# A change to a kernel

A Trainium2 kernel in Tile. Each change is traced through the code before it is run; then its result is given, and at the end why.

## The inputs

From the reference program:

~~~python
D_MODEL = 1024
BATCH = 1
SEQ = 256
DEPTH = 2
N_MIXERS = 2
RET_HEADS = 4
RET_QK_DIM = D_MODEL // RET_HEADS
RET_V_DIM = 2 * RET_QK_DIM
RET_CHUNK = 128
RET_IN_DIM = 2 * RET_HEADS * RET_QK_DIM + 2 * RET_HEADS * RET_V_DIM
NSA_HEADS = 16
NSA_GROUPS = 4
NSA_HPG = NSA_HEADS // NSA_GROUPS
NSA_HEAD_DIM = D_MODEL // NSA_HEADS
NSA_KV_DIM = NSA_GROUPS * NSA_HEAD_DIM
NSA_IN_DIM = D_MODEL + 6 * NSA_KV_DIM + 3 * NSA_HEADS
CMP_BLOCK = 32
CMP_STRIDE = 16
CMP_HIDDEN = 256
SEL_BLOCK = 64
SEL_TOP = 16
WINDOW = 512
Q_BLOCK = 128
FORCED_SCORE = 1e4
INVALID_SCORE = -1.0
D_FF = 2816
FFN_RES = 0.5
DN_ALPHA = (2 * DEPTH) ** 0.25
DN_BETA = (8 * DEPTH) ** -0.25
LN_EPS = 1e-5
GN_EPS = 1e-6
NEG_INF = -1e30
ADA_GAIN = 0.1
N_RET_LAYERS = (DEPTH + 1) // 2
N_NSA_LAYERS = DEPTH // 2
kernel_name = 'hybrid_retention_nsa_macaron_deepnorm'
_drawn_inputs = setup_inputs
def setup_inputs(seed: int = 0) -> dict:
    key = jax.random.key(seed)
    ks = jax.random.split(key, 20)
    def w(k, shape, fan_in, gain=1.0):
        return jax.random.normal(k, shape, jnp.float32) * (gain * fan_in ** -0.5)
    D = D_MODEL
    dh = NSA_HEAD_DIM
    return {
        'x': jax.random.normal(ks[0], (BATCH, SEQ, D), jnp.float32),
        'c': jax.random.normal(ks[1], (BATCH, D), jnp.float32),
        'ada_w': w(ks[2], (DEPTH, D, 9 * D), D, ADA_GAIN),
        'ada_b': 0.01 * jax.random.normal(ks[3], (DEPTH, 9 * D), jnp.float32),
        'ln_g': 1.0 + 0.02 * jax.random.normal(ks[4], (DEPTH, 3, D), jnp.float32),
        'ln_b': 0.02 * jax.random.normal(ks[5], (DEPTH, 3, D), jnp.float32),
        'ffn_w_in': w(ks[6], (DEPTH, 2, D, 2 * D_FF), D),
        'ffn_w_out': w(ks[7], (DEPTH, 2, D_FF, D), D_FF, DN_BETA),
        'ret_w_in': w(ks[8], (N_RET_LAYERS, D, RET_IN_DIM), D),
        'ret_w_out': w(ks[9], (N_RET_LAYERS, RET_HEADS * RET_V_DIM, D), RET_HEADS * RET_V_DIM, DN_BETA),
        'nsa_w_in': w(ks[10], (N_NSA_LAYERS, D, NSA_IN_DIM), D),
        'nsa_w_out': w(ks[11], (N_NSA_LAYERS, D, D), D, DN_BETA),
        'nsa_pe_k': 0.1 * jax.random.normal(ks[12], (N_NSA_LAYERS, CMP_BLOCK, dh), jnp.float32),
        'nsa_pe_v': 0.1 * jax.random.normal(ks[13], (N_NSA_LAYERS, CMP_BLOCK, dh), jnp.float32),
        'nsa_ck_w1': w(ks[14], (N_NSA_LAYERS, CMP_BLOCK * dh, CMP_HIDDEN), CMP_BLOCK * dh),
        'nsa_ck_w2': w(ks[15], (N_NSA_LAYERS, CMP_HIDDEN, dh), CMP_HIDDEN),
        'nsa_cv_w1': w(ks[16], (N_NSA_LAYERS, CMP_BLOCK * dh, CMP_HIDDEN), CMP_BLOCK * dh),
        'nsa_cv_w2': w(ks[17], (N_NSA_LAYERS, CMP_HIDDEN, dh), CMP_HIDDEN),
    }
def setup_inputs(seed=0):
    import zlib
    import numpy as np
    out = dict(_drawn_inputs(seed))
    spreads = {}
    factors = {'ada_b': 6.242, 'nsa_pe_k': 8.0, 'nsa_pe_v': 5.138, 'nsa_ck_w1': 3.168, 'nsa_ck_w2': 3.226}
    for name, (base, spread) in spreads.items():
        noise = np.random.default_rng([zlib.crc32(name.encode()), seed]).standard_normal(out[name].shape)
        drawn = base * np.exp(spread * noise) if base else spread * noise
        out[name] = jnp.asarray(drawn.astype(out[name].dtype))
    for name, factor in factors.items():
        out[name] = (out[name] * factor).astype(out[name].dtype)
    return out
~~~

## The kernel

This version passes the check below. Parts that the changes do not touch are left out, as marked.

~~~python
from contextlib import ExitStack
import numpy as np
import concourse.bass as bass
import concourse.tile as tile
from concourse import mybir
from concourse._compat import with_exitstack
F32 = mybir.dt.float32
F32R = mybir.dt.float32r
AF = mybir.ActivationFunctionType
ALU = mybir.AluOpType
AX = mybir.AxisListType
PSUM = bass.MemoryType.PSUM
DRAM = bass.MemoryType.DRAM
P = 128
D = 1024
KT = D // P
SEQ = 256
DFF = 2816
NF = DFF // P
CH = 2048
RH, RQK, RV = 4, 256, 512
NH, NG, DH = 16, 4, 64
HPG = NH // NG
NCMP, CMPB = 15, 32
HID = 256
NEG = -1e30
FAR = 1e33
ALPHA = float((2 * 2) ** 0.25)
# ... lines 29 to 32 left out
AHEAD = 2
FAR_AHEAD = 3
VCOLS = 1536
def stream_plan():
    plan = []
    def ffn(l, f):
        first = l == 0 and f == 0
        done = 0
        for i in range(NF):
            if not (first and i < NHEAD):
                plan.append(("in", l, f, i))
            elif i < KT:
                plan.append(("in0", l, f, i))
            while done < NF // 2 - TAIL and 2 * done + 3 <= i and not (first and i < NHEAD):
                plan.append(("out", l, f, done))
                done += 1
        plan.extend(("out", l, f, j) for j in range(done, NF // 2))
    ffn(0, 0)
    plan += [("rv", 0, 0), ("rv", 0, 1), ("rg", 0, 0), ("rg", 0, 1), ("rq", 0), ("rk", 0), ("rq", 1), ("rk", 1)]
    for h in range(1, RH):
        if h > 1:
            plan += [("rq", h), ("rk", h)]
        plan += [("rv", h, 0), ("rv", h, 1), ("rg", h, 0), ("rg", h, 1), ("ro", 2 * h - 2), ("ro", 2 * h - 1)]
# ... lines 56 to 63 stand in the diff
PLAN = stream_plan()
WHERE = {c: n for n, c in enumerate(PLAN)}
@with_exitstack
def tile_model(ctx, tc, io):
    nc = tc.nc
    V, A, G, T = nc.vector, nc.scalar, nc.gpsimd, nc.tensor
    const = ctx.enter_context(tc.tile_pool(name="const", bufs=1))
    wpool = ctx.enter_context(tc.tile_pool(name="wpool", bufs=2))
    work = ctx.enter_context(tc.tile_pool(name="work", bufs=2))
    psm = ctx.enter_context(tc.tile_pool(name="psm", bufs=4, space=PSUM))
    psy = ctx.enter_context(tc.tile_pool(name="psy", bufs=4, space=PSUM))
    dram = ctx.enter_context(tc.tile_pool(name="dram", bufs=1, space=DRAM))
    def bank(name, pool=None):
        pool = pool or psm
        return pool.tile([P, 512], F32, name=name, tag="y" if pool is psy else "m")
    def t4(name, shape=(P, D), dtype=F32):
        return work.tile(list(shape), dtype, name=name, tag="t4", bufs=7)
    def row_of(src, offset, name):
        r = t4(name)
        nc.sync.dma_start(r, bass.AP(tensor=src.tensor, offset=src.offset + offset, ap=[[0, P], [1, D]]))
        return r
    adab = const.tile([P, 2, 72], F32, name="adab")
    A.dma_start(adab, io["ada_b"])
    mhalf = const.tile([P, 1], F32, name="mhalf")
    G.memset(mhalf, -0.5)
    warm = const.tile([P, 1], F32, name="warm")
    A.activation(warm, mhalf, AF.Silu)
    cb = const.tile([P, D], F32, name="cb")
    nc.sync.dma_start(cb, bass.AP(tensor=io["c"].tensor, offset=io["c"].offset, ap=[[0, P], [1, D]]))
    A.activation(cb, cb, AF.Silu)
# ... lines 94 to 97 left out
    x_dram = [dram.tile([P, 2, D], F32, name=f"x_dram{s}") for s in range(5)]
    r_dram = [dram.tile([3 * KT, P], F32, name=f"r_dram{s}") for s in range(6)]
    def rstd_of(var, eps, name):
        r = work.tile([P, 1], F32, name=name, tag="rstd", bufs=4)
        G.tensor_scalar(r, var, eps, 1.0, op0=ALU.add, op1=ALU.mult)
        G.tensor_tensor(r, r, mhalf, op=ALU.pow)
# ... lines 104 to 110 left out
    ada_at, ada_tiles = [0], []
    def ada_fetch():
        l, m, k = ada_order[ada_at[0]]
        ada_at[0] += 1
        w = wpool.tile([P, D], F32, name="ada_w", tag="ada", bufs=3)
        nc.sync.dma_start(w, io["ada_w"][l, m, k])
        ada_tiles.append((l, m, k, w))
    def ada_run():
        l, m, k, w = ada_tiles.pop(0)
        u = m * KT + k
        V.scalar_tensor_tensor(w, w, 1.0, cb, op0=ALU.mult, op1=ALU.mult, accum_out=mod[:, l, u:u + 1])
# ... lines 122 to 127 left out
    ada_plan = [0, 0, 0, 0]
    def tick(at):
        n0, u0, n1, u1 = ada_plan
        while ada_tiles:
            ada_run()
        if n0 <= at < n1:
            upto = u0 - (u0 - u1) * (at - n0 + 1) // (n1 - n0)
            while ada_at[0] < min(upto, len(ada_order)):
# ... lines 136 to 143 left out
    def to_rows(s, first, n):
        def run():
            ps = bank(f"psr{s}_{first}")
            T.transpose(ps[:n * KT, :P], cols[:, s, first:first + n].rearrange("p a b -> p (a b)"), ident)
            r = work.tile([2 * KT, P], F32, name="rows", tag="rows", bufs=2)
            A.activation(r[:n * KT], ps[:n * KT, :P], AF.Copy)
            later.append([1, lambda: nc.sync.dma_start(r_dram[s][first * KT:(first + n) * KT], r[:n * KT])])
# ... lines 151 to 174 left out
        G.tensor_scalar(g, g, 1.0, rw, op0=ALU.add, op1=ALU.mult)
# ... lines 176 to 181 left out
            raws[n] = wpool.tile([P, CH], F32, name="raw", tag="raw", bufs=3)
            nc.sync.dma_start(raws[n], io["w"][n])
            fetched[0] += 1
    def prefetch(upto, vcols=VCOLS):
        while split[0] <= min(upto, len(PLAN) - 1):
            n = split[0]
            fetch(n)
            raw = raws.pop(n)
            hi = wpool.tile([P, CH], F32R, name="wh", tag="wh", bufs=5)
            lo = wpool.tile([P, CH], F32R, name="wl", tag="wl", bufs=5)
            for a in range(0, CH, CH if n else CH // 2):
                cs = slice(a, a + (CH if n else CH // 2))
                A.activation(hi[:, cs], raw[:, cs], AF.Copy)
            for e, a, b in ((V, 0, vcols), (G, vcols, CH)):
                e.tensor_tensor(lo[:, a:b], raw[:, a:b], hi[:, a:b].bitcast(F32), op=ALU.subtract)
            chunks[n] = (hi, lo)
            split[0] += 1
    def get(key, n=SEQ, ahead=AHEAD, vcols=VCOLS, far=FAR_AHEAD):
        at = WHERE[key]
        prefetch(at + ahead, vcols)
        tick(at)
        if far:
            fetch(split[0] - 1 + far)
        return [x.rearrange("p (k n) -> p k n", n=n) for x in chunks.pop(at)]
# ... lines 206 to 219 left out
    def out_side(y, t, half, w, j, f, first, last):
        (hi, lo), (fh, fl) = w, f
        cs = slice(half * 512, half * 512 + 512)
# ... lines 223 to 227 left out
        G.tensor_scalar(hi, x, 1.0, 0.0, op0=ALU.mult, op1=ALU.add)
        G.tensor_tensor(lo, x, hi.bitcast(F32), op=ALU.subtract)
    def split_psum(hi, lo, ps):
        A.activation(hi, ps, AF.Copy)
        return V.tensor_tensor(lo, ps, hi.bitcast(F32), op=ALU.subtract)
    class Parts:
        def __init__(self, total):
            self.tiles, self.total = {}, total
        def pair(self, j):
            if j not in self.tiles:
                self.tiles[j] = (work.tile([P, 2, SEQ], F32R, name="fh", tag="fh", bufs=5),
                                 work.tile([P, 2, SEQ], F32R, name="fl", tag="fl", bufs=5))
            return self.tiles[j]
        def at(self, i):
            h, l = self.pair(i // 2)
            return h[:, i % 2], l[:, i % 2]
    def banks_y(s):
        return [[bank(f"y{s}_{t}_{h}", psy) for h in range(2)] for t in range(2)]
    def outs(ys, parts, w, i):
        for t in range(2):
            for j in range(2):
                for h in range(2):
                    out_side(ys[t], t, h, w, j, parts.at(i + j), i + j == 0, False)
    def tail(ys, parts, ws, t, mid=None):
# ... lines 252 to 262 left out
    class Norm:
# ... lines 264 to 277 left out
        def half(self, t, h, y):
# ... lines 279 to 282 left out
            cs = slice(h * 512, h * 512 + 512)
# ... lines 284 to 286 left out
        def end(self, t):
# ... lines 288 to 292 left out
            for h in range(2):
                cs = slice(h * 512, h * 512 + 512)
# ... lines 295 to 297 left out
        def turn(self, t, hT, pool=None):
            for q in range(2):
                ps = bank(f"pst{self.s}_{t}_{q}", pool)
                for j in range(4):
                    k = 4 * q + j
                    T.transpose(ps[:, j * P:(j + 1) * P], self.u[t][:, k * P:(k + 1) * P], ident)
                hh, hl = [x[:, 4 * q:4 * q + 4, t * P:(t + 1) * P] for x in hT]
                last = split_psum(hh, hl, ps.rearrange("p (a b) -> p a b", a=4))
            return last
        def post(self, now):
            self.ln = self.ln_rows()
            def run(t):
                x, mv, r = self.x[t], self.mv[t], self.r[t]
                nm = work.tile([P, 1], F32, name="nm", tag="nm", bufs=2)
                G.tensor_scalar(nm, mv[:, 0:1], r, -1.0, op0=ALU.mult, op1=ALU.mult)
                G.tensor_scalar(x, x, r, nm, op0=ALU.mult, op1=ALU.add)
                G.tensor_tensor(x, x, self.ln[0], op=ALU.mult)
                G.tensor_tensor(x, x, self.ln[1], op=ALU.add)
                store = lambda: nc.sync.dma_start(x_dram[self.s][:, t, :], x)
                if now:
                    store()
                else:
                    later.append([2, store])
# ... lines 321 to 325 left out
    class Ffn:
# ... lines 327 to 331 left out
        def enter(self, ctx, hT):
            self.hT = hT
            self.pool = ctx.enter_context(tc.tile_pool(name=f"ffn{self.s}", bufs=2, reuse_waits="tile"))
# ... lines 335 to 342 left out
        def head(self, t, mid=None):
# ... lines 344 to 356 left out
            def turn():
                pt = bank(f"pat{self.s}_{t}")
                for i, sa in enumerate(sas):
                    T.transpose(pt[:, i * P:(i + 1) * P], sa, ident)
                ptv = pt.rearrange("p (a b) -> p a b", b=P)
                for i in range(0, HEAD, 2):
                    n = min(2, HEAD - i)
                    split_psum(*[x[:, :n, t * P:(t + 1) * P] for x in self.parts.pair(i // 2)], ptv[:, i:i + n])
# ... lines 365 to 384 left out
        def tail(self, t, mid=None):
# ... lines 386 to 388 left out
    def start(ffn):
        hh, hl = ffn.hT
        pss = [bank(f"p0_{i}", psm if i < 4 else psy) for i in range(NHEAD)]
        for k in range(KT):
# ... lines 393 to 403 left out
            for a, hs in ((hi, (hh, hl)), (lo, (hh,))):
                for i in range(NHEAD):
                    for u in range(2):
                        ps = pss[i][:, u * SEQ:(u + 1) * SEQ]
                        cs = slice(i * SEQ + u * P, i * SEQ + u * P + P)
# ... lines 409 to 415 left out
    class Retention:
# ... lines 417 to 419 left out
        def enter(self, ctx, hT):
            self.hT = hT
            self.pool = ctx.enter_context(tc.tile_pool(name="ret", bufs=1, reuse_waits="tile"))
# ... lines 423 to 425 left out
        def head(self, t, mid=None):
# ... lines 427 to 464 left out
        def scores(self, h, q, k):
            (qh, ql), (kh, kl) = q, k
            ps = bank(f"ps{h}")
            for j in range(2):
                o = ps[:, 0:SEQ] if j == 0 else ps[:, SEQ:SEQ + P]
                js, qs = slice(j * P, (j + 1) * P), slice(j * P, SEQ)
                for d in range(2):
                    T.matmul(o, kh[:, d, js], qh[:, d, qs], start=d == 0, stop=False)
                    T.matmul(o, kh[:, d, js], ql[:, d, qs], start=False, stop=False)
                    T.matmul(o, kl[:, d, js], qh[:, d, qs], start=False, stop=d == 1)
            s32 = self.pool.tile([P, 384], F32, name="s32", tag="s32")
            sh = self.pool.tile([P, 384], F32R, name="sh", tag="sh")
            sl = self.pool.tile([P, 384], F32R, name="sl", tag="sl")
            V.tensor_tensor(s32[:, :SEQ], ps[:, :SEQ], self.dec[:, h], op=ALU.mult)
            V.tensor_tensor(s32[:, SEQ:], ps[:, SEQ:384], self.dec[:, h, :P], op=ALU.mult)
            A.activation(sh, s32, AF.Copy)
            V.tensor_tensor(sl, s32, sh.bitcast(F32), op=ALU.subtract)
            return sh, sl
        def heads_out(self, h, s, v, sg):
            (vh, vl), turns = v, []
            for t in range(2):
                po = bank(f"po{h}_{t}")
# ... lines 487 to 499 left out
                def turn(t=t, on=on):
                    pt = bank(f"pto{h}_{t}")
                    for j in range(4):
                        T.transpose(pt[:, j * P:(j + 1) * P], on[:, j * P:(j + 1) * P], ident)
                    ptv = pt.rearrange("p (c a b) -> p c a b", c=2, a=2)
                    for c in range(2):
                        fh, fl = [x[:, :, t * P:(t + 1) * P] for x in self.parts.pair(2 * h + c)]
                        split_psum(fh, fl, ptv[:, c])
                turns.append(turn)
            return turns
        def body(self, first, ada):
            nc.sync.dma_start(self.dec, io["decay"])
            ada_plan[:] = [WHERE[("rg", 0, 1)], ada_at[0], WHERE[("rk", 3)], ada]
            w = get(("rg", 0, 1), 512)
            for t in range(2):
                self.rows("rg", 0, 1, self.pg, t, w)
            v = self.values(0, self.pv)
            sg = self.silu(0, self.pg)
            q, k = self.cols("rq", 0), self.cols("rk", 0)
            q1 = self.cols("rq", 1)
            s = self.scores(0, q, k)
            k1 = self.cols("rk", 1)
            turns = self.heads_out(0, s, v, sg)
            q, k = q1, k1
            for h in range(1, RH):
# ... lines 525 to 529 left out
                s = self.scores(h, q, k)
                sg = self.silu(h, self.full("rg", h))
                turns = self.heads_out(h, s, v, sg)
                if h == RH - 1:
                    self.norm = Norm(self.s)
                    self.norm.load_ab()
                if h == 1:
                    self.ys = banks_y(self.s)
                for c in (2 * h - 2, 2 * h - 1):
                    if c < 8 - TAIL:
                        outs(self.ys, self.parts, get(("ro", c), D), 2 * c)
            for f in turns:
                f()
        def tail(self, t, mid=None):
            if t == 0:
                self.wt = [get(("ro", j), D, 0) for j in range(8 - TAIL, 8)]
            tail(self.ys, self.parts, self.wt, t, mid)
    class Sparse:
        def __init__(self, s):
            self.s = s
            self.parts = Parts(8)
        def enter(self, ctx, hT):
            self.hT = hT
            pool = self.pool = ctx.enter_context(tc.tile_pool(name="nsa", bufs=1, reuse_waits="tile"))
            self.c = {}
            for name, shape in (("dist", [P, 2, P]), ("slope", [P, NH]), ("cbias", [P, 2, NH, 16]),
                                ("cmask", [P, 2, 16]), ("pe", [P, 2, 16]), ("w2", [P, 2, 2, DH])):
# ... lines 557 to 559 left out
            gw = t4("gw", (P, KT, 48))
            nc.sync.dma_start(gw, io["gate_w"])
            A.activation(gh, gw, AF.Copy)
            G.tensor_tensor(gl, gw, gh.bitcast(F32), op=ALU.subtract)
        def head(self, t, mid=None):
            if t == 0:
                self.w = [get(("nv", 0), 512, 0), get(("nv", 1), 512, 0), get(("nkc",), ahead=0)]
                self.vals = self.pool.tile([P, 2, 512], F32, name="vals")
                self.kc = self.pool.tile([P, 2, SEQ], F32, name="kc", tag="pT", bufs=3)
            p = bank(f"pnv{t}")
            for c in range(2):
                a_side(p, self.w[c], range(4 * c, 4 * c + 4), t, self.hT)
            A.activation(self.vals[:, t], p, AF.Copy)
            if mid is not None:
                mid()
            p = bank(f"pnkc{t}")
            a_side(p[:, :SEQ], self.w[2], range(KT), t, self.hT)
            A.activation(self.kc[:, t], p[:, :SEQ], AF.Copy)
        def pair(self, key, off=0):
            w = get(key)
            p = bank("p" + "".join(map(str, key)))
            for m in range(2):
                b_side(p[:, m * SEQ:(m + 1) * SEQ], w, m * P, P, self.hT)
            return p
        def gates(self):
            p = bank("pgate")
            b_side(p[:48, :SEQ], self.gw, 0, 48, self.hT)
            ge = self.pool.tile([48, SEQ], F32, name="ge", tag="ge")
            A.activation(ge, p[:48, :SEQ], AF.Exp, scale=-1.0)
            def turn():
                p = bank("pgt")
                for t in range(2):
                    T.transpose(p[:, t * 48:(t + 1) * 48], ge[:, t * P:(t + 1) * P], ident[:48, :48])
                self.gt = self.pool.tile([P, 2, 48], F32, name="gt")
                V.tensor_scalar(self.gt, p[:, :96].rearrange("p (a b) -> p a b", a=2), 1.0, None, op0=ALU.add)
                V.reciprocal(self.gt, self.gt)
            return turn
        def windows(self, n, p):
            pv = p.rearrange("p (m n) -> p m n", m=2)
            tt = t4(f"tt{n}", (P, NG, SEQ))
            for gp in range(2):
                for par in range(2):
                    o = tt[par * 64:par * 64 + 64, gp::2, 0:SEQ - par]
                    i = pv[gp * 64:gp * 64 + 64, :, par:SEQ]
                    if par:
                        A.activation(o, i, AF.Copy)
                    else:
                        V.tensor_copy(o, i)
            bt = t4(f"bt{n}", (P, 16, NG * NCMP))
            bh, bl = [t4(f"b{n}{x}", (P, 16, NG * NCMP), F32R) for x in range(2)]
            for g in range(NG):
                src = tt[:, g, :]
                src = bass.AP(tensor=src.tensor, offset=src.offset, ap=[list(src.ap[0]), [2, 16], [16, NCMP]])
                V.tensor_tensor(bt[:, :, g * NCMP:(g + 1) * NCMP], src,
                                self.c["pe"][:, n, :, None].to_broadcast([P, 16, NCMP]), op=ALU.add)
            A.activation(bh, bt, AF.Copy)
            V.tensor_tensor(bl, bt, bh.bitcast(F32), op=ALU.subtract)
            return bh, bl
        def hidden(self, n, wk, b):
            bh, bl = b
            ph = bank(f"ph{n}")
            o = ph[:60, :HID]
            for c in range(2):
                wh, wl = get((wk, c), HID)
                for k in range(8):
                    kk = 8 * c + k
# ... lines 626 to 646 stand in the diff
            p = bank("pkcmp")
            for m in range(2):
                T.matmul(p[:64, :60], self.c["w2"][:, 0, m], ht[:, m], start=m == 0, stop=m == 1)
            pv = p[:64, :60].rearrange("p (g n) -> p g n", g=NG)
            self.kc12 = kc = [self.pool.tile([P, NG, 16], F32R, name=f"kc{x}") for x in (1, 2)]
            for x in kc:
                G.tensor_scalar(x, ident[:, :NG * 16].rearrange("p (g n) -> p g n", g=NG), 0.0, 0.0, op0=ALU.mult, op1=ALU.add)
            for hf in range(2):
                split_psum(*[x[hf * 64:hf * 64 + 64, :, :NCMP] for x in kc], pv)
        def vals_cmp(self, ht):
            p = bank("pvcmp")
            for g in range(NG):
                for m in range(2):
                    T.matmul(p[:NCMP, g * DH:(g + 1) * DH], ht[:, m, g * NCMP:(g + 1) * NCMP],
                             self.c["w2"][:, 1, m], start=m == 0, stop=m == 1)
            self.vc = self.pool.tile([NCMP, NG, DH], F32, name="vc")
            V.tensor_copy(self.vc, p[:NCMP, :NG * DH].rearrange("p (g n) -> p g n", g=NG))
        def keys(self, p):
            k12 = [self.pool.tile([P, 2, 2, SEQ], F32R, name=f"k{x}", tag=f"k{x}") for x in (1, 2)]
            for br in range(2):
                src = p[br * 64:br * 64 + 64].rearrange("p (g n) -> p g n", g=2)
                split_psum(*[x[0:64, :, br] for x in k12], src)
            for x, e in zip(k12, (A, G)):
                i, o = x[0:64].rearrange("p g b n -> p (g b n)"), x[64:128].rearrange("p g b n -> p (g b n)")
                if e is A:
                    A.activation(o, i.bitcast(F32), AF.Copy)
                else:
                    G.tensor_scalar(o, i.bitcast(F32), 1.0, 0.0, op0=ALU.mult, op1=ALU.add)
# ... lines 675 to 681 stand in the diff
                A.activation(qs[0:64, par::2], src, AF.Copy, scale=DH ** -0.5)
                V.scalar_tensor_tensor(qs[64:128, par::2], src, DH ** -0.5, qs[0:64, par::2].bitcast(F32),
                                       op0=ALU.mult, op1=ALU.subtract)
            return qs
        def group(self, g, qs, k):
            w = lambda name, shape, bufs=2: self.pool.tile(shape, F32, name=name, tag=name, bufs=bufs)
            return dict(g=g, qs=qs, k=k, e=[None, None, None],
                        sums=w("sums", [P, 2, 2, 2, 2]), nmax=w("nmax", [P, 2, 2, 2, 2]),
                        ec=w("ec", [P, 2, HPG, 16]), cm=w("cm", [P, 2, HPG]), cs=w("cs", [P, 2, HPG]))
        def scores(self, a, pr):
            g, e = a["g"], a["e"]
            k1, k2 = [x[:, g % 2] for x in a["k"]]
            dist = self.c["dist"]
            if pr == 0:
                e[0] = t4(f"e{g}_0", (P, HPG, 2, P))
            e[1 + pr] = t4(f"e{g}_{1 + pr}", (P, 2, 2, SEQ))
            for hd in (2 * pr, 2 * pr + 1):
                sl = self.c["slope"][:, g * HPG + hd:g * HPG + hd + 1]
                q = [a["qs"][:, hd, t * P:(t + 1) * P] for t in range(2)]
# ... lines 701 to 709 stand in the diff
                                       x[:, :SEQ].rearrange("p (b n) -> p b n", b=2), op0=ALU.mult, op1=ALU.add)
# ... lines 711 to 759 stand in the diff
                    if todo[n] is None:
                        T.transpose(o[:16], ec[:, t, hd], ident)
                    elif t == 0:
                        T.transpose(o, e[0][:, hd, todo[n][0]], ident)
                    else:
                        br, j = todo[n]
                        T.transpose(o, e[1 + hd // 2][:, hd % 2, br, j * P:(j + 1) * P], ident)
                pT = self.pool.tile([P, 512], F32, name="pT", tag="pT", bufs=3)
                if todo[n] is None:
                    A.activation(pT[:16], pt[:16], AF.Copy)
                    ready.append((self.vc[:, g], pT[:NCMP]))
                else:
# ... lines 772 to 840 stand in the diff
                self.wt = [get(("no", j), D, 0) for j in range(4 - TAIL, 4)]
# ... lines 842 to 848 stand in the diff
    stages[0].enter(inner, h)
    start(stages[0])
    for s, part in enumerate(stages):
        part.body(NHEAD if s == 0 else HEAD, ada_by[s])
        norm = part.norm
        if s == 5:
            for t in range(2):
                part.tail(t, lambda: norm.half(t, 0, part.ys[t]))
                norm.half(t, 1, part.ys[t])
                norm.end(t)
# ... lines 859 to 872 stand in the diff
        inner = ExitStack()
        nxt.enter(inner, h)
        prefetch(at + 3)
        nxt.head(0, lambda: norm.turn(1, h, psy))
        prefetch(at + 4)
        nxt.head(1)
        norm.post(s == 3)
    inner.close()
def blocks(w):
    return w.reshape(-1, P, w.shape[1]).transpose(1, 0, 2)
def chunk(inp, key):
    kind = key[0]
    cat = np.concatenate
    if kind in ("in", "in0", "out"):
        _, l, f, i = key
        if kind == "out":
            return blocks(inp["ffn_w_out"][l, f][2 * i * P:(2 * i + 2) * P])
        w = inp["ffn_w_in"][l, f]
        if kind == "in":
            return blocks(cat([w[:, i * P:(i + 1) * P], w[:, DFF + i * P:DFF + (i + 1) * P]], 1))
        r = w[i * P:(i + 1) * P]
        n = NHEAD * P
        return np.stack([r[:, :n].reshape(P, NHEAD, P), r[:, DFF:DFF + n].reshape(P, NHEAD, P)], 2)
# ... lines 896 to 905 left out
    if kind in ("ck", "cv"):
        return blocks(inp[f"nsa_{kind}_w1"][0][key[1] * 1024:(key[1] + 1) * 1024])
    if kind == "no":
        return blocks(inp["nsa_w_out"][0][2 * key[1] * P:(2 * key[1] + 2) * P])
    w = inp["nsa_w_in"][0]
    kv = [w[:, D + 256 * j:D + 256 * (j + 1)] for j in range(6)]
    if kind == "nkc":
        return blocks(kv[0])
    if kind == "nvc":
        return blocks(kv[1])
    if kind == "nv":
        return blocks(cat([kv[3], kv[5]], 1)[key[1] * 512:(key[1] + 1) * 512])
    if kind == "nq":
# ... lines 919 to 921 left out
def constants():
    f = np.float32
    i = np.arange(P)
    lg = np.log(f(1.0) - np.exp2(f(-5.0) - np.arange(RH, dtype=f)))
    d = np.arange(SEQ)[None, :] - i[:, None]
    decay = np.where(d[:, None, :] >= 0, np.exp(lg[None, :, None] * np.maximum(d, 0)[:, None, :].astype(f)), 0.0)
    decay = (decay * RQK ** -0.5).astype(f)
    far = (P + i[:, None] - i[None, :]).astype(f)
    near = np.where(i[:, None] >= i[None, :], i[:, None] - i[None, :], FAR).astype(f)
    slopes = np.exp2(f(-8.0) * np.arange(1, NH + 1, dtype=f) / f(NH)).astype(f)
    end = np.arange(16) * 16 + CMPB - 1
    t = i[:, None] + P * np.arange(2)[None, :]
    dc = t[:, :, None] - end
    ok = (dc >= 0) & (np.arange(16) < NCMP)
    cbias = np.where(ok[:, :, None, :], -slopes[:, None] * dc[:, :, None, :].astype(f), f(NEG)).astype(f)
    return {
        "ident": np.eye(P, dtype=f),
        "decay": np.ascontiguousarray(decay),
        "dist": np.ascontiguousarray(np.stack([far, near], 1)),
        "slope": np.ascontiguousarray(np.broadcast_to(-slopes, (P, NH))),
        "cbias": np.ascontiguousarray(cbias),
        "cmask": np.ascontiguousarray(ok.astype(f)),
    }
def layout(inp):
    c = np.ascontiguousarray
    x = inp["x"][0]
    out = {
        "x": c(x.reshape(2, P, D).transpose(1, 0, 2)),
        "xT": c(x.T.reshape(KT, P, SEQ).transpose(1, 0, 2)),
        "c": c(inp["c"][0]),
        "ada_w": c(inp["ada_w"].transpose(0, 2, 1).reshape(2, 9, KT, P, D)),
        "ada_b": c(inp["ada_b"].reshape(2, 72, P).transpose(2, 0, 1)),
        "ln_cols": c(np.stack([inp["ln_g"], inp["ln_b"]]).reshape(2, 6, KT, P).transpose(3, 0, 1, 2)),
        "ln_rows": c(np.stack([inp["ln_g"], inp["ln_b"]]).reshape(2, 6, D)),
        "gate_w": c(blocks(inp["nsa_w_in"][0][:, D + 6 * 256:])),
        "pe": c(np.stack([inp["nsa_pe_k"][0], inp["nsa_pe_v"][0]]).reshape(2, 16, P).transpose(2, 0, 1)),
        "w2": c(np.stack([inp["nsa_ck_w2"][0], inp["nsa_cv_w2"][0]]).reshape(2, 2, P, DH).transpose(2, 0, 1, 3)),
    }
    w = np.empty((len(PLAN), P, CH), np.float32)
    for n, key in enumerate(PLAN):
        w[n] = chunk(inp, key).reshape(P, CH)
    out["w"] = w
    out.update(constants())
    return out
def kernel(**inputs):
    import concourse.bacc as bacc
    from concourse.bass_utils import run_bass_kernel_spmd
    arrays = layout({k: np.asarray(v) for k, v in inputs.items()})
    nc = bacc.Bacc("TRN2", target_bir_lowering=False, num_devices=1, dynamic_dma_scratch_size=1024)
    io = {k: nc.dram_tensor(f"in_{k}", a.shape, mybir.dt.from_np(a.dtype), kind="ExternalInput").ap()
# ... lines 972 to 978 stand in the diff
~~~

## The check

Each version is built for the chip and then run in the instruction-level simulator with its race detector on. The run must end, and the outputs must be finite and agree with the reference within bounds. A version can fail by a data race, a semaphore race, a deadlock, NaN or inf, wrong values, a read of memory that it has not written, or a refusal by the build. The simulator fills memory that was never written with NaN and refuses most reads of bytes that still belong to an earlier tile. Tile gives a tile its slot at its first write; tiles of one tag take their slots in the order in which the code first writes them, while other ready work may be reordered; a deadlock over slots is found when the kernel is built.

## Change 1, to the kernel above

~~~diff
--- before.py
+++ after.py
@@ -56,8 +56,8 @@
     plan += [("ro", 6), ("ro", 7)]
     ffn(0, 1)
     ffn(1, 0)
-    plan += [("nv", 0), ("nv", 1), ("nkc",), ("nvc",), ("nk", 0), ("ck", 0), ("ck", 1), ("nq", 0)]
-    plan += [("cv", 0), ("cv", 1), ("nq", 1), ("nk", 1), ("nq", 2), ("nq", 3)]
+    plan += [("nv", 0), ("nv", 1), ("nkc",), ("nvc",), ("nk", 0), ("nq", 0), ("nq", 1)]
+    plan += [("ck", 0), ("ck", 1), ("cv", 0), ("cv", 1), ("nk", 1), ("nq", 2), ("nq", 3)]
     plan += [("no", j) for j in range(4)]
     ffn(1, 1)
     return plan
@@ -626,21 +626,23 @@
                     T.matmul(o, bh[:, kk], wh[:, k], start=kk == 0, stop=False)
                     T.matmul(o, bh[:, kk], wl[:, k], start=False, stop=False)
                     T.matmul(o, bl[:, kk], wh[:, k], start=False, stop=kk == 15)
-            hx = self.pool.tile([60, HID], F32, name="hx", tag="hx")
-            hu = self.pool.tile([60, HID], F32, name="hu", tag="hu")
+            hx = self.pool.tile([60, HID], F32, name="hx", tag="hx", bufs=2)
+            c0 = float(np.sqrt(2.0 / np.pi))
             V.tensor_copy(hx, o)
+            hu = self.pool.tile([60, HID], F32, name="hu", tag="hu", bufs=2)
             G.tensor_tensor(hu, hx, hx, op=ALU.mult)
-            c0 = float(np.sqrt(2.0 / np.pi))
             G.tensor_scalar(hu, hu, 0.044715 * c0, c0, op0=ALU.mult, op1=ALU.add)
             G.tensor_tensor(hu, hu, hx, op=ALU.mult)
-            A.activation(hu, hu, AF.Tanh)
-            V.scalar_tensor_tensor(hx, hu, 1.0, hx, op0=ALU.add, op1=ALU.mult)
+            A.activation(hu, hu, AF.Exp, scale=-2.0)
+            V.tensor_scalar(hu, hu, 1.0, None, op0=ALU.add)
+            V.reciprocal(hu, hu)
+            V.tensor_tensor(hx, hu, hx, op=ALU.mult)
             def turn():
                 p = bank(f"pht{n}")
                 for m in range(2):
                     T.transpose(p[:, m * 60:(m + 1) * 60], hx[:, m * P:(m + 1) * P], ident[:60, :60])
                 ht = self.pool.tile([P, 2, 60], F32, name="ht", tag=f"ht{n}")
-                A.activation(ht, p[:, :120].rearrange("p (a b) -> p a b", a=2), AF.Copy, scale=0.5)
+                A.activation(ht, p[:, :120].rearrange("p (a b) -> p a b", a=2), AF.Copy)
                 return ht
             return turn
         def keys_cmp(self, ht):
@@ -675,7 +677,7 @@
             return k12
         def queries(self, g):
             p = self.pair(("nq", g))
-            qs = t4(f"qs{g}", (P, HPG, SEQ), F32R)
+            qs = wpool.tile([P, HPG, SEQ], F32R, name=f"qs{g}", tag="ada", bufs=3)
             qv = p.rearrange("p (m n) -> p m n", m=2)
             for par in range(2):
                 src = qv[par * 64:par * 64 + 64]
@@ -701,9 +703,6 @@
                 x, y = bank(f"px{g}_{hd}", psy), bank(f"py{g}_{hd}", psy)
                 for n, kk in enumerate((k1, k2)):
                     T.matmul(x[:, :SEQ], q[0], kk[:, :, :P], start=n == 0, stop=n == 1)
-                for t in range(2):
-                    for n in range(2):
-                        T.matmul(x[:, SEQ + 16 * t:SEQ + 16 * t + 16], q[t], self.kc12[n][:, g], start=n == 0, stop=n == 1)
                 for n, kk in enumerate((k1, k2)):
                     T.matmul(y, q[1], kk.rearrange("p b n -> p (b n)"), start=n == 0, stop=n == 1)
                 V.scalar_tensor_tensor(e[0][:, hd], dist[:, 1:2, :].to_broadcast([P, 2, P]), sl,
@@ -711,49 +710,57 @@
                 V.scalar_tensor_tensor(e[1 + pr][:, hd % 2], dist.rearrange("p j n -> p (j n)")[:, None, :]
                                        .to_broadcast([P, 2, SEQ]), sl,
                                        y.rearrange("p (b n) -> p b n", b=2), op0=ALU.mult, op1=ALU.add)
-                V.tensor_tensor(a["ec"][:, :, hd], x[:, SEQ:SEQ + 32].rearrange("p (t n) -> p t n", t=2),
-                                self.c["cbias"][:, :, g * HPG + hd], op=ALU.add)
             hs = slice(2 * pr, 2 * pr + 2)
             V.tensor_reduce(a["nmax"][:, pr, 0], e[0][:, hs], axis=AX.X, op=ALU.max, negate=True)
             V.tensor_reduce(a["nmax"][:, pr, 1], e[1 + pr], axis=AX.X, op=ALU.max, negate=True)
-            if pr == 1:
-                ec, cm = a["ec"], a["cm"]
-                V.tensor_reduce(cm, ec, axis=AX.X, op=ALU.max)
-                ev = ec.rearrange("p a b c -> p (a b) c")
-                G.tensor_tensor(ev, ev, cm.rearrange("p a b -> p (a b)")[:, :, None].to_broadcast([P, 8, 16]),
-                                op=ALU.subtract)
+        def scores_cmp(self, a):
+            g, ec, cm = a["g"], a["ec"], a["cm"]
+            x = bank(f"pxc{g}")
+            for hd in range(HPG):
+                for t in range(2):
+                    o = x[:, (t * HPG + hd) * 16:(t * HPG + hd + 1) * 16]
+                    for n in range(2):
+                        T.matmul(o, a["qs"][:, hd, t * P:(t + 1) * P], self.kc12[n][:, g], start=n == 0, stop=n == 1)
+            V.tensor_tensor(ec, x[:, :P].rearrange("p (t h n) -> p t h n", t=2, h=HPG),
+                            self.c["cbias"][:, :, g * HPG:(g + 1) * HPG], op=ALU.add)
+            V.tensor_reduce(cm, ec, axis=AX.X, op=ALU.max)
+            ev = ec.rearrange("p a b c -> p (a b) c")
+            G.tensor_tensor(ev, ev, cm.rearrange("p a b -> p (a b)")[:, :, None].to_broadcast([P, 8, 16]),
+                            op=ALU.subtract)
+        def gates_of(self, g):
+            return self.gt[:, :, g * 12:(g + 1) * 12].rearrange("p t (h b) -> p t h b", b=3)
+        def exps_cmp(self, a):
+            g, ec, cs = a["g"], a["ec"], a["cs"]
+            A.activation(ec, ec, AF.Exp)
+            V.tensor_reduce(cs, ec, axis=AX.X, op=ALU.add)
+            V.reciprocal(cs, cs)
+            G.tensor_tensor(cs, cs, self.gates_of(g)[:, :, :, 0], op=ALU.mult)
+            for t in range(2):
+                G.tensor_tensor(ec[:, t], ec[:, t], self.c["cmask"][:, t, None, :].to_broadcast([P, HPG, 16]),
+                                op=ALU.mult)
+                G.tensor_tensor(ec[:, t], ec[:, t], cs[:, t, :, None].to_broadcast([P, HPG, 16]), op=ALU.mult)
         def exps(self, a, pr):
-            g, e, nmax, sums, ec, cs = (a[x] for x in ("g", "e", "nmax", "sums", "ec", "cs"))
-            views = [[e[0][:, 2 * pr + h] if t == 0 else e[1 + pr][:, h] for h in range(2)] for t in range(2)]
-            for t in range(2):
-                for h in range(2):
-                    for br in range(2):
-                        x = views[t][h][:, br]
-                        A.activation(x, x, AF.Exp, bias=nmax[:, pr, t, h, br:br + 1],
-                                     accum_out=sums[:, pr, t, h, br:br + 1])
-            gv = self.gt[:, :, g * 12:(g + 1) * 12].rearrange("p t (h b) -> p t h b", b=3)
-            V.reciprocal(sums[:, pr], sums[:, pr])
-            G.tensor_tensor(sums[:, pr], sums[:, pr], gv[:, :, 2 * pr:2 * pr + 2, 1:], op=ALU.mult)
-            for t in range(2):
-                for h in range(2):
-                    for br in range(2):
-                        x = views[t][h][:, br]
-                        G.tensor_scalar(x, x, sums[:, pr, t, h, br:br + 1], 0.0, op0=ALU.mult, op1=ALU.add)
-            if pr == 1:
-                A.activation(ec, ec, AF.Exp)
-                V.tensor_reduce(cs, ec, axis=AX.X, op=ALU.add)
-                V.reciprocal(cs, cs)
-                G.tensor_tensor(cs, cs, gv[:, :, :, 0], op=ALU.mult)
-                for t in range(2):
-                    G.tensor_tensor(ec[:, t], ec[:, t], self.c["cmask"][:, t, None, :].to_broadcast([P, HPG, 16]),
-                                    op=ALU.mult)
-                    G.tensor_tensor(ec[:, t], ec[:, t], cs[:, t, :, None].to_broadcast([P, HPG, 16]), op=ALU.mult)
-        def mix(self, a, t, mid=None):
+            g, e, nmax, sums = (a[x] for x in ("g", "e", "nmax", "sums"))
+            every = [(t, h, br) for t in range(2) for h in range(2) for br in range(2)]
+            view = lambda t, h, br: (e[0][:, 2 * pr + h] if t == 0 else e[1 + pr][:, h])[:, br]
+            def one(t, h, br):
+                x = view(t, h, br)
+                A.activation(x, x, AF.Exp, bias=nmax[:, pr, t, h, br:br + 1], accum_out=sums[:, pr, t, h, br:br + 1])
+                if br == 1 and h == 1:
+                    s = sums[:, pr, t]
+                    V.reciprocal(s, s)
+                    G.tensor_tensor(s, s, self.gates_of(g)[:, t, 2 * pr:2 * pr + 2, 1:], op=ALU.mult)
+                    for i in every:
+                        if i[0] == t:
+                            x = view(*i)
+                            G.tensor_scalar(x, x, sums[:, pr, t, i[1], i[2]:i[2] + 1], 0.0, op0=ALU.mult, op1=ALU.add)
+            return [lambda i=i: one(*i) for i in every]
+        def mix(self, a, t):
             g, e, ec = a["g"], a["e"], a["ec"]
             todo = [(br, j) for j in range(t + 1) for br in range(2)] + [None]
-            po = bank(f"pno{g}_{t}")
             ready = []
-            def turn(n):
+            def turn():
+                n = len(ready)
                 pt = bank(f"ppt{g}_{t}_{n}")
                 for hd in range(HPG):
                     o = pt[:, hd * P:(hd + 1) * P]
@@ -772,69 +779,80 @@
                     br, j = todo[n]
                     A.activation(pT, pt, AF.Copy)
                     ready.append((self.vals[:, j, br * 256 + g * DH:br * 256 + (g + 1) * DH], pT))
-            turn(0)
-            turn(1)
-            if mid is not None:
-                mid()
-            for n in range(len(todo)):
-                T.matmul(po[:64, :], *ready[n], start=n == 0, stop=n == len(todo) - 1)
-                if n + 2 < len(todo):
-                    turn(n + 2)
-            fh, fl = self.parts.pair(g)
-            pov = po[:64].rearrange("p (h n) -> p h n", h=HPG)
-            for par in range(2):
-                o, l = [x[par * 64:par * 64 + 64, :, t * P:(t + 1) * P] for x in (fh, fl)]
-                split_psum(o, l, pov[:, par::2])
+            def begin():
+                turn()
+                turn()
+            def run(between, n_between=2, after=None):
+                po = bank(f"pno{g}_{t}")
+                for n in range(len(todo)):
+                    for _ in range(n_between):
+                        if between:
+                            between.pop(0)()
+                    T.matmul(po[:64, :], *ready[n], start=n == 0, stop=n == len(todo) - 1)
+                    if n + 2 < len(todo):
+                        turn()
+                    elif n + 2 == len(todo) and after is not None:
+                        after()
+                fh, fl = self.parts.pair(g)
+                pov = po[:64].rearrange("p (h n) -> p h n", h=HPG)
+                for par in range(2):
+                    o, l = [x[par * 64:par * 64 + 64, :, t * P:(t + 1) * P] for x in (fh, fl)]
+                    split_psum(o, l, pov[:, par::2])
+            return begin, run
         def body(self, first, ada):
-            ada_plan[:] = [WHERE[("nvc",)], ada_at[0], WHERE[("nq", 1)], ada]
+            ada_plan[:] = [0, 0, 0, 0]
+            pv = self.pair(("nvc",))
             p = bank("pkct")
             for m in range(2):
                 for t in range(2):
                     T.transpose(p[:, m * SEQ + t * P:][:, :P], self.kc[:, t, m * P:(m + 1) * P], ident)
             bk = self.windows(0, p)
-            pv = self.pair(("nvc",))
-            bv = self.windows(1, pv)
             k = self.keys(self.pair(("nk", 0)))
-            hk = self.hidden(0, "ck", bk)
             q0 = self.queries(0)
             gt = self.gates()
-            hk = hk()
-            gt()
-            self.keys_cmp(hk)
             a = self.group(0, q0, k)
             self.scores(a, 0)
-            self.exps(a, 0)
+            gt()
             self.scores(a, 1)
-            self.exps(a, 1)
+            bv = self.windows(1, pv)
+            es = self.exps(a, 0) + self.exps(a, 1)
+            for f in es[:8]:
+                f()
+            q1 = self.queries(1)
+            hk = self.hidden(0, "ck", bk)
+            for f in es[8:]:
+                f()
             hv = self.hidden(1, "cv", bv)
-            q = self.queries(1)
-            hv = hv()
-            for g in (1, 2):
-                b = self.group(g, q, k)
-                def both(pr):
-                    self.scores(b, pr)
-                    if g == 1 and pr == 0:
-                        self.vals_cmp(hv)
-                self.mix(a, 0, lambda: both(0))
-                self.exps(b, 0)
-                self.mix(a, 1, lambda: both(1))
-                self.exps(b, 1)
+            self.keys_cmp(hk())
+            self.scores_cmp(a)
+            self.exps_cmp(a)
+            b = self.group(1, q1, k)
+            self.scores(b, 0)
+            self.vals_cmp(hv())
+            self.scores(b, 1)
+            self.scores_cmp(b)
+            for g in range(4):
+                m0, m1 = self.mix(a, 0), self.mix(a, 1)
+                m0[0]()
+                if g in (1, 2):
+                    b = self.group(g + 1, q, k)
+                    self.scores(b, 0)
+                    self.scores(b, 1)
+                    self.scores_cmp(b)
+                if g < 3:
+                    self.exps_cmp(b)
+                    es = self.exps(b, 0) + self.exps(b, 1)
+                m0[1](es, 2, m1[0])
+                m1[1](es)
                 a = b
-                if g == 1:
+                if g == 0:
                     k = self.keys(self.pair(("nk", 1)))
-                q = self.queries(g + 1)
-            b = self.group(3, q, k)
-            self.scores(b, 0)
-            self.exps(b, 0)
-            self.scores(b, 1)
-            self.exps(b, 1)
-            self.mix(a, 0)
-            self.mix(a, 1)
-            self.norm = Norm(self.s)
-            self.ys = banks_y(self.s)
-            outs(self.ys, self.parts, get(("no", 0), D), 0)
-            self.mix(b, 0)
-            self.mix(b, 1)
+                if g < 2:
+                    q = self.queries(g + 2)
+                if g == 2:
+                    self.norm = Norm(self.s)
+                    self.ys = banks_y(self.s)
+                    outs(self.ys, self.parts, get(("no", 0), D), 0)
             self.norm.load_ab()
         def tail(self, t, mid=None):
             if t == 0:
@@ -842,7 +860,7 @@
             tail(self.ys, self.parts, self.wt, t, mid)
     stages = [Ffn(0), Retention(1), Ffn(2), Ffn(3), Sparse(4), Ffn(5)]
     starts = [None, ("rv", 0, 0), ("in", 0, 1, 0), ("in", 1, 0, 0), ("nv", 0), ("in", 1, 1, 0)]
-    ada_by = [40, 64, 92, 122, 136, 144]
+    ada_by = [40, 70, 106, 144, 144, 144]
     new_h = lambda: tuple(work.tile([P, KT, SEQ], F32R, name=n, tag=n, bufs=1) for n in ("hh", "hl"))
     inner = ExitStack()
     h = new_h()
@@ -859,14 +877,15 @@
             break
         nxt = stages[s + 1]
         at = WHERE[starts[s + 1]]
-        prefetch(at + 1)
+        prefetch(at, 512)
         h = new_h()
         part.tail(0, lambda: norm.half(0, 0, part.ys[0]))
         norm.half(0, 1, part.ys[0])
         norm.end(0)
-        prefetch(at + 2, 512)
+        prefetch(at + 1, 512)
         part.tail(1, lambda: norm.turn(0, h))
         norm.half(1, 0, part.ys[1])
+        prefetch(at + 2, 512)
         norm.half(1, 1, part.ys[1])
         norm.end(1)
         inner.close()
@@ -972,7 +991,7 @@
           for k, a in arrays.items()}
     io["out"] = nc.dram_tensor("out_0", (SEQ, D), F32, kind="ExternalOutput").ap()
     with tile.TileContext(nc) as tc:
-        if True:
+        with tc.manual_schedule(engines=None):
             tile_model(tc, io)
     r = run_bass_kernel_spmd(nc, [{f"in_{k}": a for k, a in arrays.items()}], core_ids=[0])
     return np.asarray(r.results[0]["out_0"]).reshape(1, SEQ, D)
~~~

### Trace

1. The diff, hunk by hunk.
 - `stream_plan`: `nq 0`, `nq 1` move ahead of `ck 0`, `ck 1`; `cv` moves ahead of `nk 1`.
 - `hidden`: tags `hx`, `hu` get `bufs=2`; Tanh becomes Exp(-2u), +1, reciprocal, multiply; the 0.5 scale leaves `ht`.
 - `queries`: `qs` moves from tag `t4` (7) to `wpool` tag `ada` (3).
 - `scores`: compressed scores leave bank `px`; new `scores_cmp` uses one `m` bank; `exps` becomes a list of closures.
 - `mix`: returns `begin` and `run`.
 - `body`: reordered; `ada_plan` zeroed.
 - `ada_by` raised to 144 by stage 3.
 - Stage transition: prefetch points and `vcols` shift.
 - `if True` becomes `tc.manual_schedule(engines=None)`.

2. Plan against use. The order is nv0, nv1, nkc, nvc, nk0, nq0, nq1, ck0, ck1, cv0, cv1, nk1, nq2, nq3, no. `body` gets nvc, nk0, nq0, nq1, ck0, ck1, cv0, cv1, then at g=0 nk1 and nq2, at g=1 nq3, at g=2 no0. The sequences agree, and `layout` fills `w` from the same `PLAN`, so every `chunks.pop(at)` finds its own weights.

3. Gelu arithmetic. 0.5·x·(1+tanh u) equals x/(1+exp(-2u)). `G.tensor_scalar(hu, hu, 0.044715 * c0, c0, ...)` followed by the multiply with `hx` gives u, and `AF.Copy` without 0.5 matches. Could Exp overflow? The inputs carry `'nsa_ck_w1': 3.168` and `'nsa_pe_k': 8.0`. If the keys have unit spread, the spread of `hx` is near 3.168·sqrt(1+0.64) = 4.1, and an entry of -11 gives u near -56 and exp(112), beyond fp32. The reciprocal of inf is 0 and the product is a zero, which is the correct limit. An intermediate inf is therefore plausible, but it does not spread to the output.

4. Tag `ada`. A `qs` tile is 4·256·4 = 4096 bytes, the same as `[P, D]` F32. `tick` runs `while ada_tiles: ada_run()` before anything else, and `ada_plan[:] = [0, 0, 0, 0]` stops fetches in this body. qs0, qs1, qs2 take three slots. qs3 is made at g=1, after group 0's `scores` and `scores_cmp`, so a slot has come free. 2·9·8 = 144 modulation pieces equals `ada_by`, so none is left over.

5. Group tiles have `bufs=2`. At g=1, group 2 takes the slot of group 0, whose `m1[1](es)` has already been written into the program. `k1`/`k2` have one slot; `keys(nk 1)` comes at g=0 after both `scores(b, pr)` and `scores_cmp(b)` of group 1. `scores(b)` at g=1 indexes `g % 2` = 0 and at g=2 gives 1. These lifetimes fit.

6. `scores_cmp`: the offset (t·4+hd)·16 reaches 128 columns in one bank, and each two-matmul group is finished before the next starts. The view `(t h n)` matches that layout and the `cbias` slice [P, 2, 4, 16]. The columns are disjoint, so clearing of written-bits by a later start harms no open sum.

7. `exps`/`run`: `es` has 16 closures. In m0 there are three `ready` entries with two closures each, 6 in all; m1 has five trips and takes 10. All 16 run before `a = b`. In `one`, the reciprocal of `sums[:, pr, t]` comes at h=1, br=1, after all four accumulations. For group 0, `es[:8]` and `es[8:]` cover both pairs before `mix`.

8. Tag `t4`, `bufs=7`, under the new body. First writes run in this order: tt0, bt0, b00 (`bh`), b01 (`bl`) from `windows(0, p)`; then e0_0, e0_1 and e0_2 from `scores(a, 0)` and `scores(a, 1)`; then tt1, bt1, b10, b11 from `windows(1, pv)`. When does each become free? tt0 ends at the `bt0` adds, and bt0 ends at the `bl0` subtract. b00 and b01 are read by `T.matmul(o, bh[:, kk], wh[:, k], ...)` in `hidden(0, "ck", bk)`, which now stands after `windows(1, pv)`. The e tiles are read by the `es` closures and then by `mix`, later still.

9. Walk the slots through `windows(1)`. Before it, five are held: b00, b01, e0_0, e0_1, e0_2. tt1 makes six and bt1 seven. tt1 ends once the four adds into bt1 are done, so b10 takes its slot: seven again. Then `V.tensor_tensor(bl, bt, bh.bitcast(F32), op=ALU.subtract)` must open b11 while it still reads bt1 and b10. Live at that instruction: b00, b01, e0_0, e0_1, e0_2, bt1, b10, b11, which is eight tiles against seven slots. `gw` and the norm rows can only add holders, never remove one.

10. Did the old body meet this? There `windows(1, bv)` ran before any `scores`, with no e tile alive: b00, b01, bt1, b10, b11 are five, so it fit. Moving three e tiles ahead of `windows(1)` makes the shortage.

11. Can the wait of b11 be met? It needs b00 or b01 freed, hence the last `hidden(0)` matmuls. These use `get(("ck", 1), HID)`. With `AHEAD = 2`, `get(("nq", 0))` prefetches only through ck0; ck1 is split by `get(("nq", 1))` in `self.queries(1)`, after `windows(1)`. That split includes `e.tensor_tensor(lo[:, a:b], ...)` with `(V, 0, vcols)`, a vector instruction behind the stalled subtract. ScalarE, VectorE and GpSimdE queues are strict FIFO, as the Trainium skill's PSUM page states. So V waits for T, T waits for ck1's `lo`, and `lo` sits behind V's wait. The e tiles offer no exit: their readers in `mix` come after `keys_cmp(hk())`, which depends on the same `hidden(0)`.

12. Does reordering break the cycle? Under the old `if True`, a scheduler could lift ck1's split over the subtract. The new line `with tc.manual_schedule(engines=None)` asks for the written order; its exact builder behaviour is not printed. Under written order the cycle is closed; under free reordering it could open. This is the main uncertainty.

13. Remaining places. `pv` holds one of four `m` banks from `nvc` to `windows(1)`, while pkct, pnk0, pnq0, pgate and pgt pass through the other three and free promptly. The transition's prefetch shift moves splits and the raw fetches that follow them; the prefetch still reaches `at + 3` before the first `nxt.head`. The omitted `Norm` and `tail` lines are not judged.

14. Weighing. The eight-against-seven count in `t4` follows from printed lines, and the written order of V makes it a cycle that the build would meet before any value is computed. The overflow in step 3 would come only at run time and ends in a correct zero. The forecast is a slot deadlock found at build.

Verdict before the run: it deadlocks (chance of passing: 13 in 100).

### Result

The version deadlocked.

~~~text
DeadlockException: Deadlock detected!
Tile raw_8298 (needed by I-8299, InstDMACopy from kernel.py::183) is waiting for a slot of tag 'raw' (without tag= or offset=, a tile's tag is its name) of pool 'wpool' (bufs=3); all of that tag's slots are held by raw_7987, raw_8062, raw_8126.
Tile b11_8266 (needed by I-8272, InstTensorTensor from kernel.py::616) is waiting for a slot of tag 't4' of pool 'work' (bufs=7); all of that tag's slots are held by b00_8049, b01_8050, b10_8265, bt1_8264, e0_0_8214, e0_1_8215, e0_2_8240.
If the tiles on a line above must be live at the same time, raise bufs= for their tag or give some of them another tag.
  line 993, in kernel: with tile.TileContext(nc) as tc:
~~~

## Trying a fix

Step 9 found this: the second line's `b11` needs an eighth `t4` tile while the seven named ones are held. The first line's `raw` wait is step 11's unsplit ck1, seen from the fetches. Moving `windows(1, pv)` ahead of `scores` removes one simultaneous holder without raising `bufs`.

~~~diff
--- before.py
+++ after.py
@@ -808,4 +808,5 @@
                     T.transpose(p[:, m * SEQ + t * P:][:, :P], self.kc[:, t, m * P:(m + 1) * P], ident)
             bk = self.windows(0, p)
+            bv = self.windows(1, pv)
             k = self.keys(self.pair(("nk", 0)))
             q0 = self.queries(0)
@@ -815,5 +816,4 @@
             gt()
             self.scores(a, 1)
-            bv = self.windows(1, pv)
             es = self.exps(a, 0) + self.exps(a, 1)
             for f in es[:8]:
~~~

At `b11` only `b00`, `b01`, `bt1` and `b10` are live, so it is the fifth tile. Then `bt1` ends, and `e0_0`, `e0_1`, `e0_2` bring the count to exactly seven. Group 1's e tiles follow both `hidden` calls, which free the four b tiles. The `pv` bank is released earlier. The margin is zero at `e0_2`, and a left-out `t4` holder or a later hidden fault in the new order remains the risk. Chance of passing: 77 in 100.

The patched version produced NaN or inf.

~~~text
NonfiniteError: dt.float32@hu_8419_set:[[256, 60], [1, 256]]_acted has 76 nonfinite elements, 0.49479166666666663%
~~~

### A second try, on top of the first

The first cause held: the slot deadlock is gone, and a fault that it hid now shows. The message names `hu`, [60, 256], with 76 of 15,360 elements nonfinite, which is its 0.4948 percent. In `hidden`, u is 0.0357x³ + 0.798x, and `A.activation(hu, hu, AF.Exp, scale=-2.0)` leaves fp32 once -2u passes about 88.7, near x = -10. With the spread of 4.1 from step 3, that is about 2.4 spreads out, or 0.7 percent, matching the count. Step 3 saw the infinity but took the zero after the reciprocal as sufficient; the check refuses the intermediate itself. The change's switch from `AF.Tanh`, which is bounded, set it off. A repair can bound u from below before Exp. The clamp keeps the new form and serves both calls of `hidden`, whereas restoring `AF.Tanh` would undo it.

~~~diff
--- before.py
+++ after.py
@@ -634,4 +634,5 @@
             G.tensor_scalar(hu, hu, 0.044715 * c0, c0, op0=ALU.mult, op1=ALU.add)
             G.tensor_tensor(hu, hu, hx, op=ALU.mult)
+            V.tensor_scalar(hu, hu, -40.0, None, op0=ALU.max)
             A.activation(hu, hu, AF.Exp, scale=-2.0)
             V.tensor_scalar(hu, hu, 1.0, None, op0=ALU.add)
~~~

With u at least -40, Exp returns at most about 5.5e34; adding 1, the reciprocal near 1.8e-35 and the product with `hx` all stay finite normal numbers. Clamped elements differ from the true near-zero gelu by under 1e-33. `gates` also uses Exp, but its argument is likely within a few units. The new vector instruction waits only on earlier work and opens no tile. What remains is a later race or value fault not yet reached. Chance of passing: 85 in 100.

The patched version passed the check.

The passing run confirms both hunks together: the slot cycle is gone, and `hu` stays finite (the patched version was not run on a chip). Both faults are cured, and the change keeps its split scores, its closures and its Exp form. What goes is the placing of the second `windows` behind group 0's `scores`, and VectorE gains one instruction in each call of `hidden`. `gates` still has an unbounded `AF.Exp` with `scale=-1.0`, a place to mend the same way; the second try's bound on its argument is a guess about the data. The second try's 0.7 percent is also an estimate: it would be about 108 elements against the 76 in the message, so it is near the count and does not match it. The clamp leaves the output as it was to within the 1e-33 of the try; what it removes is the infinity in `hu`, which the check refuses.

## Why change 1 failed

When all slots of its tag are held, a tile waits until an earlier holder's last use, and an instruction's own operands hold slots while it opens its output; that a tile gets its slot at its first write comes from the check's description. Before the change `windows(1, pv)` ran with no e tile alive, which protected these lines.

The second fault has its own rule: under this check an intermediate such as `hu` must stay finite in fp32, even where the next operation would turn an infinity into the right zero. It comes from the second run. `AF.Tanh` is bounded and protected the old line.

On a chip. The build stops while the instructions are being ordered, so no program exists and nothing reaches a chip.

The trace in hindsight. The forecast was right. Step 9 decided it, and step 11's plan positions recount correctly: counted from nv0 as 0, nq0 is 5, ck0 is 7, ck1 is 8.

Step 10 misquotes: "`windows(1, bv)`"; the code reads `windows(1, pv)`. Its count of five stands. Step 1 is wrong that `cv` moves ahead of `nk 1`: the old plan already had `("cv", 0), ("cv", 1)` before `("nk", 1)`; what changed is that `nq 1` now stands before them.

The result settles step 12's doubt: no reordering opened the cycle. That step rested on a guess about `manual_schedule`; whether `if True` would have escaped is not run.

Step 3 predicted the overflow and its place rightly, but steps 3 and 14 discounted it because it ends in a correct zero. The first try's run showed that the check refuses the infinity in `hu` itself, so the change held two faults. The second stuck tag, `raw`, was not foreseen. Step 6 ends on a true result with a wrong reason: disjoint columns alone do not protect an open sum from a later start in the same bank; what protects it is that each two-matmul group is finished before the next starts.

To carry over. When a block of code moves across another that draws from the same tile tag, count the live tiles at each first write, the opening instruction's own operands included. Then check whether the read that would free a slot depends on work queued behind the waiting instruction. When Exp replaces a bounded function, check whether its result can leave the range of fp32, and bound its argument where it can, even if the final limit is right.
